# Row softmax at temperature 0.5 over 16384 rows of 512

A Trainium2 kernel in Tile, and a series of changes to it. Each change is traced through the code, then its result is given.

The 16384 rows are cut into eight chunks of 128 partitions by 16 rows, and the chunks pass through six slots of one tile, `data`. The sync engine loads the chunks, and before it reuses slots 0 and 1 for chunks 6 and 7 it waits for `stored[0]` and `stored[1]`. For each of eleven blocks the vector engine takes the negated row maximum and doubles it into `bias`; the scalar engine then computes the exponential in place row by row, with the row sums in `sums`. The vector engine inverts the sums and scales most rows, the scalar engine scales the others and issues the store of each chunk. The whole body is one critical section ordered by the kernel's own semaphores: `loaded` and `stored` count DMAs, while `vector_done` and `scalar_done` count engine instructions.

## The reference

~~~python
import numpy as np
def setup_inputs():
    batch, seq, dim = 16, 1024, 512
    return {
        "x": np.random.randn(batch, seq, dim).astype(np.float32),
    }
def reference(x: np.ndarray) -> np.ndarray:
    temp = 0.5
    x_scaled = x / temp
    x_max = np.max(x_scaled, axis=-1, keepdims=True)
    exp_x = np.exp(x_scaled - x_max)
    return (exp_x / np.sum(exp_x, axis=-1, keepdims=True)).astype(np.float32)
import numpy as _np_drawn
_drawn = setup_inputs
def setup_inputs():
    _np_drawn.random.seed(32153532)
    return _drawn()
~~~

## The kernel

This version passes the check below.

~~~python
from contextlib import ExitStack
import concourse.bass as bass
import concourse.tile as tile
from concourse import bass_utils, mybir
from concourse._compat import with_exitstack
@with_exitstack
def kernel_body(
    ctx: ExitStack,
    tc: tile.TileContext,
    x: bass.AP,
    out: bass.AP,
):
    nc = tc.nc
    fp32 = mybir.dt.float32
    P = nc.NUM_PARTITIONS
    AX = mybir.AxisListType.X
    EXP = mybir.ActivationFunctionType.Exp
    COPY = mybir.ActivationFunctionType.Copy
    MAX = mybir.AluOpType.max
    D = x.shape[-1]
    xf = x.flatten_outer_dims()
    of = out.flatten_outer_dims()
    N = xf.shape[0]
    G = 16
    C = N // (P * G)
    assert C * P * G == N
    BUFS = 6
    xr = xf.rearrange("(c p g) d -> c p g d", p=P, g=G)
    outr = of.rearrange("(c p g) d -> c p g d", p=P, g=G)
    WHOLE = [(0, G)]
    LOADS = [[(0, 4), (4, G)]] + [WHOLE] * (C - 1)
    BLOCKS = [[(0, 4), (4, 8), (8, G)]] + [WHOLE] * (C - 2) + [[(0, 8), (8, G)]]
    blocks = [(c, lo, hi) for c in range(C) for lo, hi in BLOCKS[c]]
    n = len(blocks)
    pool = ctx.enter_context(tc.tile_pool(name="data", bufs=1))
    data = pool.tile([P, BUFS, G, D], fp32, name="xt")
    negmax = pool.tile([P, C, G], fp32, name="negmax")
    bias = pool.tile([P, C, G], fp32, name="bias")
    sums = pool.tile([P, C, G], fp32, name="sums")
    recip = pool.tile([P, C, G], fp32, name="recip")
    warm = pool.tile([P, 1], fp32, name="warm")
    ctx.enter_context(tc.tile_critical(no_gpsimd_drain=True))
    vector_done = tc.alloc_semaphore("vector_done")
    scalar_done = tc.alloc_semaphore("scalar_done")
    loaded = {
        (c, hi): tc.alloc_semaphore(f"loaded_{c}_{hi}")
        for c in range(C)
        for _, hi in LOADS[c]
    }
    stored = [tc.alloc_semaphore(f"stored_{c}") for c in range(C)]
    sync_program, vector_program, scalar_program = [], [], []
    counts = {"vector": 0, "scalar": 0}
    def sync(emit):
        sync_program.append(emit)
    def vector(emit, counted=True):
        vector_program.append((emit, counted))
        counts["vector"] += counted
        return counts["vector"]
    def scalar(emit, times=1):
        scalar_program.append((emit, times))
        counts["scalar"] += times
        return counts["scalar"]
    def rows(c, lo, hi):
        return data[:, c % BUFS, lo:hi, :]
    def load(c, lo, hi):
        nc.sync.dma_start(out=rows(c, lo, hi), in_=xr[c][:, lo:hi, :]).then_inc(
            loaded[c, hi], 16
        )
    for c in range(C):
        if c >= BUFS:
            sync(lambda c=c: nc.sync.wait_ge(stored[c - BUFS], 16))
        for lo, hi in LOADS[c]:
            sync(lambda c=c, lo=lo, hi=hi: load(c, lo, hi))
    for c in range(C - BUFS, C):
        sync(lambda c=c: nc.sync.wait_ge(stored[c], 16))
    warmed = vector(lambda: nc.vector.memset(warm, 0.0))
    scalar(lambda: nc.scalar.wait_ge(vector_done, warmed), 0)
    scalar(lambda: nc.scalar.activation(out=warm, in_=warm, func=EXP))
    shifted, summed, inverted, scaled = {}, {}, {}, {}
    arrived = set()
    def shift(i):
        c, lo, hi = blocks[i]
        end = min(e for k, e in loaded if k == c and e >= hi)
        if (c, end) not in arrived:
            vector(lambda: nc.vector.wait_ge(loaded[c, end], 16), False)
            arrived.add((c, end))
        done = vector(
            lambda: nc.vector.tensor_reduce(
                negmax[:, c, lo:hi], rows(c, lo, hi), axis=AX, op=MAX, negate=True
            )
        )
        vector(lambda: nc.vector.wait_ge(vector_done, done), False)
        shifted[i] = vector(
            lambda: nc.vector.tensor_scalar_mul(
                bias[:, c, lo:hi], negmax[:, c, lo:hi], 2.0
            )
        )
    def exponential(c, g):
        row = data[:, c % BUFS, g, :]
        return nc.scalar.activation(
            out=row,
            in_=row,
            func=EXP,
            bias=bias[:, c, g],
            scale=2.0,
            accum_out=sums[:, c, g],
        )
    def exponential_loop(c, lo, hi):
        with nc.scalar.Fori(lo, hi) as g:
            exponential(c, bass.ds(g, 1)).then_inc(scalar_done, 1)
    def exponentials(i):
        c, lo, hi = blocks[i]
        need = shifted[i]
        scalar(lambda: nc.scalar.wait_ge(vector_done, need), 0)
        summed[i] = scalar(lambda: exponential_loop(c, lo, hi), hi - lo)
    def scale_vector(i):
        c, lo, hi = blocks[i]
        k = hi - lo - (hi - lo) // 8
        vector(lambda: nc.vector.wait_ge(scalar_done, summed[i]), False)
        done = inverted[i] = vector(
            lambda: nc.vector.reciprocal(recip[:, c, lo:hi], sums[:, c, lo:hi])
        )
        vector(lambda: nc.vector.wait_ge(vector_done, done), False)
        part = rows(c, lo, lo + k)
        factor = recip[:, c, lo : lo + k].unsqueeze(2).broadcast_to((P, k, D))
        scaled[i] = vector(lambda: nc.vector.tensor_mul(part, part, factor))
    def scale_scalar(i):
        c, lo, hi = blocks[i]
        for g in range(hi - (hi - lo) // 8, hi):
            row = data[:, c % BUFS, g, :]
            if g == hi - (hi - lo) // 8:
                scalar(lambda: nc.scalar.wait_ge(vector_done, inverted[i]), 0)
            scalar(
                lambda row=row, g=g: nc.scalar.activation(
                    out=row, in_=row, func=COPY, scale=recip[:, c, g : g + 1]
                )
            )
    def store(i):
        c, lo, hi = blocks[i]
        if hi < G:
            return
        need = counts["scalar"]
        scalar(lambda: nc.scalar.wait_ge(vector_done, scaled[i]), 0)
        scalar(lambda: nc.scalar.wait_ge(scalar_done, need), 0)
        scalar(
            lambda: nc.scalar.dma_start(out=outr[c], in_=rows(c, 0, G)).then_inc(
                stored[c], 16
            ),
            0,
        )
    shift(0)
    shift(1)
    exponentials(0)
    for i in range(n):
        if i + 1 < n:
            exponentials(i + 1)
        scale_vector(i)
        scale_scalar(i)
        if i + 2 < n:
            shift(i + 2)
        store(i)
    for emit in sync_program:
        emit()
    for emit, counted in vector_program:
        instruction = emit()
        if counted:
            instruction.then_inc(vector_done, 1)
    for emit, times in scalar_program:
        instruction = emit()
        if times == 1:
            instruction.then_inc(scalar_done, 1)
_INS = ['x']
_OUTS = [((16, 1024, 512), 'float32')]
def kernel(**inputs):
    import numpy as _np
    import concourse.bacc as _bacc
    import concourse.tile as _tile
    from concourse import mybir as _mybir
    from concourse.bass_utils import run_bass_kernel_spmd as _run
    nc = _bacc.Bacc("TRN2", target_bir_lowering=False, num_devices=1)
    arrays, args = {}, []
    for name in _INS:
        a = _np.ascontiguousarray(inputs[name])
        if a.dtype.kind in "iu":
            a = a.astype(_np.int64)
        arrays[f"in_{name}_dram"] = a
        args.append(nc.dram_tensor(f"in_{name}_dram", a.shape, _mybir.dt.from_np(a.dtype), kind="ExternalInput").ap())
    for i, (shape, dtype) in enumerate(_OUTS):
        dt = _mybir.dt.from_np(_np.dtype(dtype))
        args.append(nc.dram_tensor(f"out_{i}_dram", shape, dt, kind="ExternalOutput").ap())
    with _tile.TileContext(nc) as tc:
        kernel_body(tc, *args)
    r = _run(nc, [arrays], core_ids=[0])
    got = tuple(r.results[0][f"out_{i}_dram"] for i in range(len(_OUTS)))
    return got[0]
~~~

## The check

Each version is built for the chip and then run in the instruction-level simulator with its race detector on. The run must end, and the outputs must be finite and agree with the reference within bounds. A version can fail by a data race (a PSUM bank conflict among them), a semaphore race, a deadlock, NaN or inf, wrong values, a read of memory that it has not written, or a refusal by the build. The simulator fills memory that was never written with NaN and refuses most reads of bytes that still belong to an earlier tile. Tile gives a tile its slot at its first write; tiles of one tag take their slots in the order in which the code first writes them, while other ready work may be reordered; a deadlock over slots is found when the kernel is built.

## Change 1, to the kernel above

~~~diff
--- before.py
+++ after.py
@@ -39,7 +39,6 @@
     sums = pool.tile([P, C, G], fp32, name="sums")
     recip = pool.tile([P, C, G], fp32, name="recip")
     warm = pool.tile([P, 1], fp32, name="warm")
-    ctx.enter_context(tc.tile_critical(no_gpsimd_drain=True))
     vector_done = tc.alloc_semaphore("vector_done")
     scalar_done = tc.alloc_semaphore("scalar_done")
     loaded = {
@@ -63,7 +62,7 @@
     def rows(c, lo, hi):
         return data[:, c % BUFS, lo:hi, :]
     def load(c, lo, hi):
-        nc.sync.dma_start(out=rows(c, lo, hi), in_=xr[c][:, lo:hi, :]).then_inc(
+        return nc.sync.dma_start(out=rows(c, lo, hi), in_=xr[c][:, lo:hi, :]).then_inc(
             loaded[c, hi], 16
         )
     for c in range(C):
@@ -159,16 +158,23 @@
         if i + 2 < n:
             shift(i + 2)
         store(i)
+    own = "ordered by the kernel's own semaphores"
+    outside = []
     for emit in sync_program:
-        emit()
-    for emit, counted in vector_program:
-        instruction = emit()
-        if counted:
-            instruction.then_inc(vector_done, 1)
-    for emit, times in scalar_program:
-        instruction = emit()
-        if times == 1:
-            instruction.then_inc(scalar_done, 1)
+        outside.append(emit())
+    with tc.tile_critical(no_gpsimd_drain=True) as vector_section:
+        for emit, counted in vector_program:
+            instruction = emit()
+            if counted:
+                instruction.then_inc(vector_done, 1)
+        for emit, times in scalar_program:
+            instruction = emit()
+            if times == 1:
+                instruction.then_inc(scalar_done, 1)
+    with tc.tile_critical(no_gpsimd_drain=True):
+        for c in range(C - BUFS, C - 1):
+            nc.sync.wait_ge(stored[c], 16)
+    nc.scalar.dma_start(out=outr[C - 1], in_=rows(C - 1, 0, G))
 _INS = ['x']
 _OUTS = [((16, 1024, 512), 'float32')]
 def kernel(**inputs):
~~~

The change issues the `sync_program` loads and waits outside any critical section, puts the vector and scalar programs in one section, and adds a closing section of `stored` waits and a final store. Two things are to be checked: whether the first section can start before the loads that wait on `stored[0]` and `stored[1]` finish, and whether the last store reads `data` only after chunk `C - 1` is scaled.

`C` is 8 and `BUFS` is 6, so the sync list holds the loads of chunks 0 to 5, `wait_ge(stored[0], 16)`, the load of chunk 6, `wait_ge(stored[1], 16)`, the load of chunk 7, then the waits on `stored[2]` to `stored[7]`. Outside a section, each load is a tracked write of `data`. The section that follows reads and writes `data` and is scheduled as one unit, so it starts only when all these loads have finished, chunk 6 included.

The load of chunk 6 stands behind `wait_ge(stored[0], 16)`. `stored[0]` is raised by the store that `store(2)` appends to `scalar_program`, and that list is emitted inside the section. So `stored[0]` stays at 0 until the section runs; if the load of chunk 6 is kept behind its wait, the section waits for chunk 6, and the store that would add 16 waits inside the section. The circle is then closed.

The last store reads slot 7 % 6 = 1 of `data`, which the section writes, so it is ordered behind the section. That place holds, but the section likely never starts.

Verdict: it deadlocks.

Result: the version deadlocked.

~~~text
DeadlockException: Deadlock detected!
  line 197, in kernel: with _tile.TileContext(nc) as tc:
~~~

## Change 2, to the kernel above

~~~diff
--- before.py
+++ after.py
@@ -42,61 +42,50 @@
     ctx.enter_context(tc.tile_critical(no_gpsimd_drain=True))
     vector_done = tc.alloc_semaphore("vector_done")
     scalar_done = tc.alloc_semaphore("scalar_done")
-    loaded = {
-        (c, hi): tc.alloc_semaphore(f"loaded_{c}_{hi}")
-        for c in range(C)
-        for _, hi in LOADS[c]
-    }
-    stored = [tc.alloc_semaphore(f"stored_{c}") for c in range(C)]
-    sync_program, vector_program, scalar_program = [], [], []
-    counts = {"vector": 0, "scalar": 0}
-    def sync(emit):
-        sync_program.append(emit)
-    def vector(emit, counted=True):
-        vector_program.append((emit, counted))
-        counts["vector"] += counted
-        return counts["vector"]
-    def scalar(emit, times=1):
-        scalar_program.append((emit, times))
-        counts["scalar"] += times
-        return counts["scalar"]
+    vectors, scalars = [0], [0]
+    def vector(instruction):
+        instruction.then_inc(vector_done, 1)
+        vectors[0] += 1
+        return vectors[0]
+    def scalar(instruction, times=1):
+        instruction.then_inc(scalar_done, 1)
+        scalars[0] += times
+        return scalars[0]
     def rows(c, lo, hi):
         return data[:, c % BUFS, lo:hi, :]
-    def load(c, lo, hi):
-        nc.sync.dma_start(out=rows(c, lo, hi), in_=xr[c][:, lo:hi, :]).then_inc(
-            loaded[c, hi], 16
-        )
+    loaded, stored = {}, {}
+    def load(c):
+        for lo, hi in LOADS[c]:
+            loaded[c, hi] = tc.alloc_semaphore(f"loaded_{c}_{hi}")
+            nc.sync.dma_start(out=rows(c, lo, hi), in_=xr[c][:, lo:hi, :]).then_inc(
+                loaded[c, hi], 16
+            )
     for c in range(C):
+        stored[c] = tc.alloc_semaphore(f"stored_{c}")
         if c >= BUFS:
-            sync(lambda c=c: nc.sync.wait_ge(stored[c - BUFS], 16))
-        for lo, hi in LOADS[c]:
-            sync(lambda c=c, lo=lo, hi=hi: load(c, lo, hi))
-    for c in range(C - BUFS, C):
-        sync(lambda c=c: nc.sync.wait_ge(stored[c], 16))
-    warmed = vector(lambda: nc.vector.memset(warm, 0.0))
-    scalar(lambda: nc.scalar.wait_ge(vector_done, warmed), 0)
-    scalar(lambda: nc.scalar.activation(out=warm, in_=warm, func=EXP))
+            nc.sync.wait_ge(stored[c - BUFS], 16)
+        load(c)
+    warmed = vector(nc.vector.memset(warm, 0.0))
+    nc.scalar.wait_ge(vector_done, warmed)
+    scalar(nc.scalar.activation(out=warm, in_=warm, func=EXP))
     shifted, summed, inverted, scaled = {}, {}, {}, {}
     arrived = set()
     def shift(i):
         c, lo, hi = blocks[i]
         end = min(e for k, e in loaded if k == c and e >= hi)
         if (c, end) not in arrived:
-            vector(lambda: nc.vector.wait_ge(loaded[c, end], 16), False)
+            nc.vector.wait_ge(loaded[c, end], 16)
             arrived.add((c, end))
         done = vector(
-            lambda: nc.vector.tensor_reduce(
+            nc.vector.tensor_reduce(
                 negmax[:, c, lo:hi], rows(c, lo, hi), axis=AX, op=MAX, negate=True
             )
         )
-        vector(lambda: nc.vector.wait_ge(vector_done, done), False)
+        nc.vector.wait_ge(vector_done, done)
         shifted[i] = vector(
-            lambda: nc.vector.tensor_scalar_mul(
-                bias[:, c, lo:hi], negmax[:, c, lo:hi], 2.0
-            )
+            nc.vector.tensor_scalar_mul(bias[:, c, lo:hi], negmax[:, c, lo:hi], 2.0)
         )
-    def exponential(c, g):
-        row = data[:, c % BUFS, g, :]
+    def exponential(c, g, row):
         return nc.scalar.activation(
             out=row,
             in_=row,
@@ -105,33 +94,31 @@
             scale=2.0,
             accum_out=sums[:, c, g],
         )
-    def exponential_loop(c, lo, hi):
-        with nc.scalar.Fori(lo, hi) as g:
-            exponential(c, bass.ds(g, 1)).then_inc(scalar_done, 1)
     def exponentials(i):
         c, lo, hi = blocks[i]
-        need = shifted[i]
-        scalar(lambda: nc.scalar.wait_ge(vector_done, need), 0)
-        summed[i] = scalar(lambda: exponential_loop(c, lo, hi), hi - lo)
+        nc.scalar.wait_ge(vector_done, shifted[i])
+        with nc.scalar.Fori(lo, hi) as g:
+            g = bass.ds(g, 1)
+            row = data[:, c % BUFS, g, :]
+            summed[i] = scalar(exponential(c, g, row), hi - lo)
     def scale_vector(i):
         c, lo, hi = blocks[i]
         k = hi - lo - (hi - lo) // 8
-        vector(lambda: nc.vector.wait_ge(scalar_done, summed[i]), False)
-        done = inverted[i] = vector(
-            lambda: nc.vector.reciprocal(recip[:, c, lo:hi], sums[:, c, lo:hi])
-        )
-        vector(lambda: nc.vector.wait_ge(vector_done, done), False)
+        nc.vector.wait_ge(scalar_done, summed[i])
+        inverted[i] = vector(nc.vector.reciprocal(recip[:, c, lo:hi], sums[:, c, lo:hi]))
+        nc.vector.wait_ge(vector_done, inverted[i])
         part = rows(c, lo, lo + k)
         factor = recip[:, c, lo : lo + k].unsqueeze(2).broadcast_to((P, k, D))
-        scaled[i] = vector(lambda: nc.vector.tensor_mul(part, part, factor))
+        scaled[i] = vector(nc.vector.tensor_mul(part, part, factor))
     def scale_scalar(i):
         c, lo, hi = blocks[i]
+        if hi - lo < 8:
+            return
+        nc.scalar.wait_ge(vector_done, inverted[i])
         for g in range(hi - (hi - lo) // 8, hi):
             row = data[:, c % BUFS, g, :]
-            if g == hi - (hi - lo) // 8:
-                scalar(lambda: nc.scalar.wait_ge(vector_done, inverted[i]), 0)
             scalar(
-                lambda row=row, g=g: nc.scalar.activation(
+                nc.scalar.activation(
                     out=row, in_=row, func=COPY, scale=recip[:, c, g : g + 1]
                 )
             )
@@ -139,15 +126,9 @@
         c, lo, hi = blocks[i]
         if hi < G:
             return
-        need = counts["scalar"]
-        scalar(lambda: nc.scalar.wait_ge(vector_done, scaled[i]), 0)
-        scalar(lambda: nc.scalar.wait_ge(scalar_done, need), 0)
-        scalar(
-            lambda: nc.scalar.dma_start(out=outr[c], in_=rows(c, 0, G)).then_inc(
-                stored[c], 16
-            ),
-            0,
-        )
+        nc.scalar.wait_ge(vector_done, scaled[i])
+        nc.scalar.wait_ge(scalar_done, scalars[0])
+        nc.scalar.dma_start(out=outr[c], in_=rows(c, 0, G)).then_inc(stored[c], 16)
     shift(0)
     shift(1)
     exponentials(0)
@@ -159,16 +140,8 @@
         if i + 2 < n:
             shift(i + 2)
         store(i)
-    for emit in sync_program:
-        emit()
-    for emit, counted in vector_program:
-        instruction = emit()
-        if counted:
-            instruction.then_inc(vector_done, 1)
-    for emit, times in scalar_program:
-        instruction = emit()
-        if times == 1:
-            instruction.then_inc(scalar_done, 1)
+    for c in range(C - BUFS, C):
+        nc.sync.wait_ge(stored[c], 16)
 _INS = ['x']
 _OUTS = [((16, 1024, 512), 'float32')]
 def kernel(**inputs):
~~~

The change drops the deferred `sync_program`, `vector_program` and `scalar_program` lists and emits each instruction where it is described. Two things are to be checked: whether each engine's queue still meets its waits and increments in an order that can always advance, and whether the one `then_inc` inside `Fori` raises `scalar_done` by the `hi - lo` that `summed[i]` counts.

The sync queue holds the loads of chunks 0 to 5, the wait on `stored[0]`, chunk 6, the wait on `stored[1]`, chunk 7, and six closing waits. On the scalar queue `exponentials(i + 1)` waits for `shifted[i + 1]`, which the vector queue carries ahead of `scale_vector(i)`. `scale_vector(i)` waits for `summed[i]`, whose loop stands ahead of `exponentials(i + 1)`. Chunk 6 is block 8: its `shift(8)` comes in iteration 6, while `store(2)` raises `stored[0]` in iteration 2. Chunk 7 starts at block 9, shifted in iteration 7, and `store(3)` raises `stored[1]`. Every wait, an engine's wait on its own counter included, names work that can finish without it, so all of them advance.

In `exponentials` the loop body holds one activation with `then_inc(scalar_done, 1)`. `Fori(lo, hi)` runs it `hi - lo` times, so a 16-row block adds 16, and `scalar(..., hi - lo)` adds 16 to `scalars[0]`. The total is 1 warm-up, 128 exponentials and 15 copies, 144 on both sides, and the last store's `wait_ge(scalar_done, scalars[0])` is met exactly.

Verdict: it passes the check.

Result: the version passed the check.

## Change 3, on top of change 2

~~~diff
--- before.py
+++ after.py
@@ -56,12 +56,12 @@
     loaded, stored = {}, {}
     def load(c):
         for lo, hi in LOADS[c]:
-            loaded[c, hi] = tc.alloc_semaphore(f"loaded_{c}_{hi}")
+            loaded[c, hi] = nc.alloc_semaphore(f"loaded_{c}_{hi}")
             nc.sync.dma_start(out=rows(c, lo, hi), in_=xr[c][:, lo:hi, :]).then_inc(
                 loaded[c, hi], 16
             )
     for c in range(C):
-        stored[c] = tc.alloc_semaphore(f"stored_{c}")
+        stored[c] = nc.alloc_semaphore(f"stored_{c}")
         if c >= BUFS:
             nc.sync.wait_ge(stored[c - BUFS], 16)
         load(c)
@@ -72,7 +72,9 @@
     arrived = set()
     def shift(i):
         c, lo, hi = blocks[i]
-        end = min(e for k, e in loaded if k == c and e >= hi)
+        for end in (e for k, e in list(loaded) if k == c):
+            if end >= hi or (c, end) in arrived:
+                break
         if (c, end) not in arrived:
             nc.vector.wait_ge(loaded[c, end], 16)
             arrived.add((c, end))
@@ -140,8 +142,9 @@
         if i + 2 < n:
             shift(i + 2)
         store(i)
-    for c in range(C - BUFS, C):
+    for c in range(BUFS - 4, C):
         nc.sync.wait_ge(stored[c], 16)
+    nc.all_engine_barrier(sem_only=True)
 _INS = ['x']
 _OUTS = [((16, 1024, 512), 'float32')]
 def kernel(**inputs):
~~~

The change allocates the `loaded` and `stored` semaphores from `nc`, rewrites how `shift` picks `end`, and adds an all-engine barrier after the final waits. Two things are to be checked: whether `shift` waits on `loaded[0, 16]` before `tensor_reduce` reads rows 4 to 16 of chunk 0, and whether the `nc` semaphores start at zero and stay distinct from those `tc` allocates.

`LOADS[0]` is `[(0, 4), (4, G)]`, so chunk 0 has the ends 4 and 16 in `loaded`. `shift(0)` is the block of rows 0 to 4: end 4 meets `end >= hi`, the vector engine waits for `loaded[0, 4]`, and `(0, 4)` joins `arrived`. `shift(1)` is the block of rows 4 to 8. Its first candidate is again 4; `4 >= 8` is false, but `(0, 4)` is in `arrived`, so the loop breaks with `end` equal to 4. The test `(c, end) not in arrived` is then false and no wait is emitted.

`tensor_reduce` on `rows(0, 4, 8)` thus follows the 2048-element reduction of block 0, about 2 µs of work. Those rows belong to the second load, 3 MiB or nearly 9 µs at the HBM rate, whose landing `loaded[0, 16]` reports. Slot 0 is in its first use, so `data` is read where nothing has been written.

The 17 `nc` semaphores do not decide this. The one wait on them ahead of the read in the vector queue is for `loaded[0, 4]`, which reports the first load alone.

Verdict: it reads memory that it has not written, or goes out of bounds.

Result: the version read memory that it had not written, or went out of bounds.

~~~text
RuntimeError: Attempt to read data for sbuf tensor xt_58 (id: 6) accessed memory that's uninitialized
~~~

## Change 4, to the kernel above

~~~diff
--- before.py
+++ after.py
@@ -39,7 +39,6 @@
     sums = pool.tile([P, C, G], fp32, name="sums")
     recip = pool.tile([P, C, G], fp32, name="recip")
     warm = pool.tile([P, 1], fp32, name="warm")
-    ctx.enter_context(tc.tile_critical(no_gpsimd_drain=True))
     vector_done = tc.alloc_semaphore("vector_done")
     scalar_done = tc.alloc_semaphore("scalar_done")
     loaded = {
@@ -71,8 +70,6 @@
             sync(lambda c=c: nc.sync.wait_ge(stored[c - BUFS], 16))
         for lo, hi in LOADS[c]:
             sync(lambda c=c, lo=lo, hi=hi: load(c, lo, hi))
-    for c in range(C - BUFS, C):
-        sync(lambda c=c: nc.sync.wait_ge(stored[c], 16))
     warmed = vector(lambda: nc.vector.memset(warm, 0.0))
     scalar(lambda: nc.scalar.wait_ge(vector_done, warmed), 0)
     scalar(lambda: nc.scalar.activation(out=warm, in_=warm, func=EXP))
@@ -108,15 +105,29 @@
     def exponential_loop(c, lo, hi):
         with nc.scalar.Fori(lo, hi) as g:
             exponential(c, bass.ds(g, 1)).then_inc(scalar_done, 1)
-    def exponentials(i):
-        c, lo, hi = blocks[i]
-        need = shifted[i]
-        scalar(lambda: nc.scalar.wait_ge(vector_done, need), 0)
-        summed[i] = scalar(lambda: exponential_loop(c, lo, hi), hi - lo)
+    def exponentials(i, lo, hi):
+        c, first, _ = blocks[i]
+        if lo == first:
+            need = shifted[i]
+            scalar(lambda: nc.scalar.wait_ge(vector_done, need), 0)
+        if c == 0 or hi - lo < 4:
+            for g in range(lo, hi):
+                summed[i] = scalar(lambda g=g: exponential(c, slice(g, g + 1)))
+        else:
+            summed[i] = scalar(lambda: exponential_loop(c, lo, hi), hi - lo)
+    def parts(i):
+        c, lo, hi = blocks[i]
+        cut = hi - 2 if c == 1 else hi
+        return (i, lo, cut), (i, cut, hi)
+    def vector_rows(i):
+        c, lo, hi = blocks[i]
+        b = hi - lo
+        return b - (3 if 1 < c < C - 1 else b // 8)
     def scale_vector(i):
         c, lo, hi = blocks[i]
-        k = hi - lo - (hi - lo) // 8
-        vector(lambda: nc.vector.wait_ge(scalar_done, summed[i]), False)
+        k = vector_rows(i)
+        need = summed[i]
+        vector(lambda: nc.vector.wait_ge(scalar_done, need), False)
         done = inverted[i] = vector(
             lambda: nc.vector.reciprocal(recip[:, c, lo:hi], sums[:, c, lo:hi])
         )
@@ -126,9 +137,9 @@
         scaled[i] = vector(lambda: nc.vector.tensor_mul(part, part, factor))
     def scale_scalar(i):
         c, lo, hi = blocks[i]
-        for g in range(hi - (hi - lo) // 8, hi):
+        for g in range(lo + vector_rows(i), hi):
             row = data[:, c % BUFS, g, :]
-            if g == hi - (hi - lo) // 8:
+            if g == lo + vector_rows(i):
                 scalar(lambda: nc.scalar.wait_ge(vector_done, inverted[i]), 0)
             scalar(
                 lambda row=row, g=g: nc.scalar.activation(
@@ -137,7 +148,7 @@
             )
     def store(i):
         c, lo, hi = blocks[i]
-        if hi < G:
+        if hi < G or c == C - 1:
             return
         need = counts["scalar"]
         scalar(lambda: nc.scalar.wait_ge(vector_done, scaled[i]), 0)
@@ -150,25 +161,34 @@
         )
     shift(0)
     shift(1)
-    exponentials(0)
+    exponentials(*parts(0)[0])
     for i in range(n):
         if i + 1 < n:
-            exponentials(i + 1)
+            exponentials(*parts(i + 1)[0])
         scale_vector(i)
         scale_scalar(i)
         if i + 2 < n:
             shift(i + 2)
         store(i)
-    for emit in sync_program:
-        emit()
-    for emit, counted in vector_program:
-        instruction = emit()
-        if counted:
-            instruction.then_inc(vector_done, 1)
-    for emit, times in scalar_program:
-        instruction = emit()
-        if times == 1:
-            instruction.then_inc(scalar_done, 1)
+        if i + 1 < n and parts(i + 1)[1][1] < parts(i + 1)[1][2]:
+            exponentials(*parts(i + 1)[1])
+    engines = {mybir.EngineType.SP, mybir.EngineType.Activation, mybir.EngineType.DVE}
+    ctx.enter_context(tc.manual_schedule(engines=engines))
+    with tc.tile_critical(no_gpsimd_drain=True):
+        for emit in sync_program:
+            emit()
+        for emit, counted in vector_program:
+            instruction = emit()
+            if counted:
+                instruction.then_inc(vector_done, 1)
+        for emit, times in scalar_program:
+            instruction = emit()
+            if times == 1:
+                instruction.then_inc(scalar_done, 1)
+    with tc.tile_critical(no_gpsimd_drain=True):
+        for c in range(C - BUFS, C - 1):
+            nc.sync.wait_ge(stored[c], 16)
+    nc.scalar.dma_start(out=outr[C - 1], in_=rows(C - 1, 0, G))
 _INS = ['x']
 _OUTS = [((16, 1024, 512), 'float32')]
 def kernel(**inputs):
~~~

The change narrows the critical section to the emitted programs under `manual_schedule`, re-divides exponential and scaling rows, and issues the last chunk's store outside. Two things are to be checked: whether the final `dma_start` follows every write of chunk `C - 1` in `data`, and whether `summed[i]` for the split chunk 1 counts both parts before `scale_vector` reads `sums`.

`store` returns for `c == C - 1`, so chunk 7, in slot 7 % 6 = 1, leaves by the final `dma_start`. Its rows are written by the load, by the exponentials of blocks 9 and 10, by `tensor_mul` on rows 0 to 6 and 8 to 14, and by the COPY activations on rows 7 and 15. `scale_vector` and `scale_scalar` share `vector_rows(i)`, so each row is scaled once. All these writers stand in the first section. The final `dma_start` stands outside and reads `data`, so its tracked read-after-write dependency places it behind that section.

Chunk 1 is block 3, cut at 14. Before iteration 2 the scalar count is 1 + 4 + 4 + 8 = 17. The first part makes it 31, the copy of block 2 makes it 32, and the two tail rows after `store(2)` make it 34, which is `summed[3]`. `scale_vector(3)` runs in iteration 3 and takes `need` as 34. The Trainium skill, "PSUM — Partial Sum Buffer", states that the ScalarE queue is strict FIFO, so 34 increments mean all 16 entries of `sums` for chunk 1 are written.

Verdict: it passes the check.

Result: the version passed the check.

## Change 5, on top of change 2

~~~diff
--- before.py
+++ after.py
@@ -40,8 +40,9 @@
     recip = pool.tile([P, C, G], fp32, name="recip")
     warm = pool.tile([P, 1], fp32, name="warm")
     ctx.enter_context(tc.tile_critical(no_gpsimd_drain=True))
-    vector_done = tc.alloc_semaphore("vector_done")
-    scalar_done = tc.alloc_semaphore("scalar_done")
+    ctx.enter_context(nc.cleanup_on_exit())
+    vector_done = nc.alloc_semaphore("vector_done")
+    scalar_done = nc.alloc_semaphore("scalar_done")
     vectors, scalars = [0], [0]
     def vector(instruction):
         instruction.then_inc(vector_done, 1)
@@ -56,12 +57,12 @@
     loaded, stored = {}, {}
     def load(c):
         for lo, hi in LOADS[c]:
-            loaded[c, hi] = tc.alloc_semaphore(f"loaded_{c}_{hi}")
+            loaded[c, hi] = nc.alloc_semaphore(f"loaded_{c}_{hi}")
             nc.sync.dma_start(out=rows(c, lo, hi), in_=xr[c][:, lo:hi, :]).then_inc(
                 loaded[c, hi], 16
             )
     for c in range(C):
-        stored[c] = tc.alloc_semaphore(f"stored_{c}")
+        stored[c] = nc.alloc_semaphore(f"stored_{c}")
         if c >= BUFS:
             nc.sync.wait_ge(stored[c - BUFS], 16)
         load(c)
@@ -140,8 +141,9 @@
         if i + 2 < n:
             shift(i + 2)
         store(i)
-    for c in range(C - BUFS, C):
+    for c in range(BUFS - 4, C):
         nc.sync.wait_ge(stored[c], 16)
+    nc.all_engine_barrier(sem_only=True)
 _INS = ['x']
 _OUTS = [((16, 1024, 512), 'float32')]
 def kernel(**inputs):
~~~

The change allocates all semaphores from `nc` under `nc.cleanup_on_exit()`, writes the closing waits' range as `BUFS - 4` to `C`, and adds a semaphore-only barrier. Two things are to be checked: whether every increment and wait on these semaphores is finished when the cleanup runs, and whether the closing waits with the loads' own waits cover all of `stored[0]` to `stored[7]`.

`cleanup_on_exit` is entered on `ctx`, so it closes after the body, behind `nc.all_engine_barrier(sem_only=True)`. The Trainium skill, "PSUM — Partial Sum Buffer", states that a sequencer's increment can fire while an engine instruction is in flight, so before the semaphore-only barrier an engine instruction is known to be finished by its count or by an explicit drain. `vector_done` gets 1 + 11 * 4 = 45 increments, and `scaled[10]`, which the scalar engine awaits in the last store, is 45. `scalar_done` gets 1 + 128 + 15 = 144, and the same store awaits `scalars[0]`, which is 144. The nine `loaded` semaphores are each awaited once by the vector engine through `arrived`. Each waiting engine reaches the barrier behind its own waits, so no increment or wait is open at the cleanup.

The closing range starts at `BUFS - 4`, which is 2, and ends before 8, so the sync engine awaits `stored[2]` to `stored[7]`. The loads of chunks 6 and 7 await `stored[0]` and `stored[1]`. All eight are covered, and each stands at its full 16 when the sync engine enters the barrier.

Verdict: it passes the check.

Result: the version passed the check.
